# A change to a kernel

A Trainium2 kernel in raw Bass. Each change is traced through the code before it is run; then its result is given, and at the end why.

## The inputs

From the reference program:

~~~python
D_MODEL = 2048
BATCH = 1
SEQ = 256
DEPTH = 1
CHUNK = 64
Q_BLOCK = 128
MLA_HEADS = 8
MLA_Q_LORA = 512
MLA_KV_LORA = 256
MLA_NOPE = 128
MLA_ROPE = 64
MLA_V = 128
ROPE_THETA = 10000.0
FOX_HEADS = 8
FOX_HEAD_DIM = 128
D_FF = 4 * D_MODEL
EPS = 1e-6
OFF_CQ = 0
OFF_CKV = OFF_CQ + MLA_Q_LORA
OFF_KR = OFF_CKV + MLA_KV_LORA
OFF_FQ = OFF_KR + MLA_ROPE
OFF_FK = OFF_FQ + FOX_HEADS * FOX_HEAD_DIM
OFF_FV = OFF_FK + FOX_HEADS * FOX_HEAD_DIM
OFF_FF = OFF_FV + FOX_HEADS * FOX_HEAD_DIM
OFF_G = OFF_FF + FOX_HEADS
D_IN = OFF_G + 2 * D_MODEL
kernel_name = "hybrid_mla_fox_gated_block"
_drawn_inputs = setup_inputs
def setup_inputs(seed: int = 0) -> dict:
    key = jax.random.key(seed)
    ks = jax.random.split(key, 20)
    f32 = jnp.float32
    def w(k, shape, fan_in):
        return jax.random.normal(k, shape, f32) * (fan_in ** -0.5)
    def gain(k, shape):
        return 1.0 + 0.02 * jax.random.normal(k, shape, f32)
    return {
        "x": jax.random.normal(ks[0], (BATCH, SEQ, D_MODEL), f32),
        "attn_norm": gain(ks[1], (DEPTH, D_MODEL)),
        "w_in": w(ks[2], (DEPTH, D_MODEL, D_IN), D_MODEL),
        "fox_f_bias": jax.random.uniform(ks[3], (DEPTH, FOX_HEADS), f32, 1.0, 6.0),
        "q_norm": gain(ks[4], (DEPTH, MLA_Q_LORA)),
        "w_uq": w(ks[5], (DEPTH, MLA_Q_LORA, MLA_HEADS * (MLA_NOPE + MLA_ROPE)), MLA_Q_LORA),
        "kv_norm": gain(ks[6], (DEPTH, MLA_KV_LORA)),
        "w_ukv": w(ks[7], (DEPTH, MLA_KV_LORA, MLA_HEADS * (MLA_NOPE + MLA_V)), MLA_KV_LORA),
        "w_mla_branch": w(ks[8], (DEPTH, MLA_HEADS * MLA_V, D_MODEL), MLA_HEADS * MLA_V),
        "w_fox_branch": w(ks[9], (DEPTH, FOX_HEADS * FOX_HEAD_DIM, D_MODEL), FOX_HEADS * FOX_HEAD_DIM),
        "w_out": w(ks[10], (DEPTH, D_MODEL, D_MODEL), D_MODEL),
        "mlp_norm": gain(ks[11], (DEPTH, D_MODEL)),
        "w_up": w(ks[12], (DEPTH, D_MODEL, D_FF), D_MODEL),
        "w_down": w(ks[13], (DEPTH, D_FF, D_MODEL), D_FF),
        "final_norm": gain(ks[14], (D_MODEL,)),
    }
def setup_inputs(seed=0):
    import zlib
    import numpy as np
    out = dict(_drawn_inputs(seed))
    spreads = {}
    factors = {'attn_norm': 8.0, 'q_norm': 8.0, 'kv_norm': 8.0, 'mlp_norm': 9.471, 'final_norm': 7.739}
    for name, (base, spread) in spreads.items():
        noise = np.random.default_rng([zlib.crc32(name.encode()), seed]).standard_normal(out[name].shape)
        drawn = base * np.exp(spread * noise) if base else spread * noise
        out[name] = __import__('jax').numpy.asarray(drawn.astype(out[name].dtype))
    for name, factor in factors.items():
        out[name] = (out[name] * factor).astype(out[name].dtype)
    return out
~~~

## The kernel

This version passes the check below. Parts that the changes do not touch are left out, as marked.

~~~python
import math
from contextlib import ExitStack
import numpy as np
import concourse.bass as bass
from concourse import mybir
F32 = mybir.dt.float32
F32R = mybir.dt.float32r
ALU = mybir.AluOpType
ACT = mybir.ActivationFunctionType
AX = mybir.AxisListType
P = 128
D = 2048
T = 256
TB = T // P
CHUNK = 64
HEADS = 8
DH = 128
ROPE = 64
# ... lines 19 to 22 left out
KT = D // P
# ... lines 24 to 31 left out
SLABS, COLS = 4, 256
# ... lines 33 to 36 left out
FOX_SCALE = 1.0 / math.sqrt(DH)
MLA_SCALE = 1.0 / math.sqrt(DH + ROPE)
MASKED = -3.0e38
FF = ROPE
class Stage:
    def __init__(self, name, groups, units):
        self.name, self.groups, self.units = name, groups, units
        self.g0 = self.u0 = 0
# ... lines 45 to 61 left out
    for part in range(MLP_PARTS):
# ... lines 63 to 66 left out
        s.g0, s.u0 = g, u
# ... lines 68 to 70 left out
STAGES, N_GROUPS, N_UNITS = make_stages()
S = {s.name: s for s in STAGES}
assert N_UNITS % RING == 0
def make_due():
    due = [[] for _ in range(N_UNITS)]
    for s in STAGES:
        lead = RING if s.units > 1 else RING - 1
        for g in range(s.groups):
            last = s.u0 + (g // 2 if s.units == 0.5 else (g + 1) * s.units - 1)
            due[min(last + lead, N_UNITS - 1)].append((s, g))
    return due
DUE = make_due()
C_IDENT = 0
C_MASK_FOX = C_IDENT + P
# ... lines 85 to 92 stand in the diff
C_EPS = C_RIGHT_N + HEADS
C_COUNT = C_EPS + 1
G_ATTN = 0
G_Q = G_ATTN + KT
# ... lines 97 to 100 left out
G_COUNT = G_FBIAS + 1
def constants():
# ... lines 103 to 110 left out
    half = ROPE // 2
    inv = np.float32(1.0) / np.power(np.float32(ROPE_THETA),
                                     np.arange(0, ROPE, 2, dtype=np.float32) / np.float32(ROPE))
# ... lines 114 to 120 stand in the diff
        c[copy(n), C_LEFT + (0 if n >= 2 else 1)] = 1.0
        if n < 2:
            c[copy(n), C_RIGHT_M:C_RIGHT_M + HEADS] = -np.eye(HEADS)
# ... lines 124 to 127 left out
def program(nc, stream, x_t, consts, gains, out_t):
    sbuf0 = (nc.sbuf_base + 511) // 512 * 512
    kib = 1024
    def at(name, offset, *shape, dt=F32):
        return nc.alloc_sbuf_tensor_at(name, [P, *shape], dt, offset=sbuf0 + offset)
    raw = at("raw", 0, RING, SLABS, COLS)
    hl = at("hl", 16 * kib, RING, SLABS, 2, COLS, dt=F32R)
    H = 48 * kib
    o_fox = at("o_fox", H, HEADS, 2, T, dt=F32R)
    resid = at("resid", H, KT, T)
    o = H + 16 * kib
    cst = at("cst", o, C_COUNT)
    gain = at("gain", o + 8 * kib, G_COUNT)
# ... lines 141 to 150 stand in the diff
    x_hl = at("x_hl", A, KT, 2, T, dt=F32R)
    qn = at("qn", A, HEADS, T)
    kn = at("kn", A + 8 * kib, HEADS, T)
    v_mla = at("v_mla", A + 16 * kib, TB, HEADS * DH)
    qr = at("qr", A + 24 * kib, HEADS // 2, T)
    m_hl = at("m_hl", A, KT, 2, T, dt=F32R)
    B = A + 32 * kib
    fq = at("fq", B, HEADS, T)
    fk = at("fk", B + 8 * kib, HEADS, T)
    v_fox = at("v_fox", B + 16 * kib, TB, HEADS * DH)
    cq_hl = at("cq_hl", B + 24 * kib, KQ, 2, T, dt=F32R)
    o_mla = at("o_mla", B, HEADS, 2, T, dt=F32R)
# ... lines 163 to 169 stand in the diff
    gate = at("gate", C, 2 * KT, T)
    cq_z = at("cq_z", C, KQ, T)
# ... lines 172 to 178 left out
    ff_a = at("ff_a", C + 20 * kib, T)
    ff_b = at("ff_b", C + 21 * kib, T)
    ff_c = at("ff_c", C + 22 * kib, T)
    ff_hi = at("ff_hi", C + 23 * kib, T, dt=F32R)
    final_gain = at("final_gain", C, KT, T)
    final = at("final", C + 16 * kib, KT, T)
    hn_hl = at("hn_hl", C, KT, 2, T, dt=F32R)
    E = C + 32 * kib
    ckv_hl = at("ckv_hl", E, KKV, 2, T, dt=F32R)
    k_rope = at("k_rope", E + 4 * kib, 2, T)
# ... lines 189 to 195 stand in the diff
    ctx = ExitStack()
    with ctx:
        sem = lambda name: ctx.enter_context(nc.semaphore(name))
        bank = ctx.enter_context(nc.psum_tensor("bank", [P, 8, 512], F32))
# ... lines 200 to 202 left out
        halves_used = sem("halves_used")
        group_low = sem("group_low")
        group_out = sem("group_out")
        consts_in = sem("consts_in")
        gains_in = sem("gains_in")
# ... lines 208 to 214 stand in the diff
        tree = sem("tree")
# ... lines 216 to 229 stand in the diff
        bias_ready = sem("bias_ready")
        scored = sem("scored")
# ... lines 232 to 238 left out
        o_split = sem("o_split")
        gate_done = sem("gate_done")
        full_ready = sem("full_ready")
        full_hi = sem("full_hi")
        full_split = sem("full_split")
        relu_ready = sem("relu_ready")
        resid_done = sem("resid_done")
        resid_squared = sem("resid_squared")
        resid_summed = sem("resid_summed")
# ... lines 248 to 256 left out
        FULL0 = {"y_mla": 0}
        for i in range(MLP_PARTS):
            FULL0[f"up{i}"] = S["y_mla"].groups + i * FF_GROUPS
        X_NORM, Q_NORM, KV_NORM, MLP_NORM, LAST_NORM = range(5)
        NORMED0 = {Q_NORM: 0, KV_NORM: KQ // 2}
# ... lines 262 to 267 stand in the diff
                    body(g, g)
                return
            if (last - first) % 2:
                body(first, first)
                first += 1
# ... lines 273 to 275 left out
            elif last > first:
                with eng.Fori(0, (last - first) // 2) as i:
                    body(i * 2 + first, first)
                    body(i * 2 + (first + 1), first + 1)
        def slots_of(stage, g, j):
            if stage.units == 0.5:
                return [(stage.u0 + g // 2, (stage.u0 + j // 2) % RING)]
            n = stage.units
# ... lines 284 to 290 stand in the diff
                    if stage.units == 0.5 and j % 2:
                        return
# ... lines 293 to 296 left out
                first = LOOP_FROM.get(stage.name, 0)
# ... lines 298 to 301 left out
                if stage.name in ("cq", "fq", "y_fox"):
                    first = stage.groups
                last = stage.groups - (2 if stage is STAGES[-1] else 0)
                for g in range(min(first, stage.groups)):
                    turn(g, g)
                if first < last:
                    run(eng, stage, first, last, turn)
                    first = last
# ... lines 310 to 316 stand in the diff
        @block.sync
        def _(sp):
            for n in range(RING):
                sp.dma_start(x_in[:, 4 * n:4 * n + 4], x_t[:, 4 * n:4 * n + 4]).then_inc(x_loaded[n], 16)
                sp.dma_start(raw[:, n], stream[n]).then_inc(unit_loaded[n], 16)
            with sp.Fori(1, N_UNITS // RING) as turn:
                for k in range(RING):
                    sp.wait_ge(unit_split, turn * RING + (k + 1 - RING))
                    sp.dma_start(raw[:, k], stream[bass.ds(turn * RING + k, 1)].rearrange("a p s c -> p (a s) c"))\
                      .then_inc(unit_loaded[k], 16)
            for i in range(KT // 2):
                sp.wait_ge(final_done, i + 1)
                sp.dma_start(out_t[:, 2 * i:2 * i + 2], final[:, 2 * i:2 * i + 2]).then_inc(stored, 16)
# ... lines 330 to 342 stand in the diff
            nc.gpsimd.memset(right[:].bitcast(F32), 0.0).then_inc(zeroed, 1)
            for g in range(2):
                pool.wait_ge(qr_swapped, g + 1)
                table = lambda c: cst[:, c:c + T].unsqueeze(1).broadcast_to([P, 2, T])
                nc.gpsimd.tensor_tensor(qr_swap[:, g], qr_swap[:, g], table(C_SIN), ALU.mult).then_inc(pool_step, 1)
                nc.gpsimd.tensor_tensor(qr_z[:, g], qr_z[:, g], table(C_COS), ALU.mult).then_inc(pool_step, 1)
# ... lines 349 to 371 stand in the diff
                    pe.wait_ge(unit_split, n + 1)
                    slabs = range(SLABS)
                    if stage.units == 0.5:
                        slabs = range(2 * (j % 2), 2 * (j % 2) + 2)
                    if ready is not None:
                        ready(ui)
                    for s in slabs:
                        for sub in range(2 if narrow else 1):
                            x = moving(k)
                            first, end = k == 0, k == k_tiles - 1
                            for b in range(1 if narrow else 2):
                                ps = bank[:, b0 + b]
                                at_ = P * (sub if narrow else b)
                                if values:
# ... lines 386 to 388 left out
                                    last = nc.tensor.matmul(ps[:, T:], x[:, 1, tok], hl[:, slot, s, 0],
                                                            start=False, stop=end)
                                else:
                                    nc.tensor.matmul(ps, hl[:, slot, s, 0, at_:at_ + P],
                                                     x.rearrange("p h t -> p (h t)"), start=first, stop=False)
                                    last = nc.tensor.matmul(ps[:, T:], hl[:, slot, s, 1, at_:at_ + P], x[:, 0],
                                                            start=False, stop=end)
                            k += 1
                        if s % 2:
                            last.then_inc(halves_used, 1)
                assert k == k_tiles
            def x_ready(ui):
                pe.wait_ge(x_split, ui + 1)
            def x_ready_then_sum(ui):
# ... lines 403 to 412 stand in the diff
                    group(stage, g, j, lambda k: tile[:, k], k_tiles, **kw)
                run(pe, stage, first, last, body)
            def scores(i, branch):
                done = i + 4 * (branch == "mla")
                if done:
                    pe.wait_ge(max_ready, done)
# ... lines 419 to 422 left out
                for hh in range(2):
                    h = 2 * i + hh
                    for qs, ks, c0 in ((slice(0, P), slice(0, P), 0), (slice(P, T), slice(0, T), P)):
                        dst = bank[:, 4 + hh, c0:c0 + ks.stop]
# ... lines 427 to 467 left out
            plain(S["cq"], x_hl, KT, last=1, ready=x_ready)
            plain(S["cq"], x_hl, KT, first=1, ready=x_ready_then_sum)
            plain(S["ckv"], x_hl, KT)
# ... lines 471 to 483 stand in the diff
            attend(S["gates"], x_hl, KT, "fox")
            plain(S["gates"], x_hl, KT, first=8)
            pe.wait_ge(norm_split, KQ + KKV)
            plain(S["uq_nope"], cq_hl, KQ)
# ... lines 488 to 494 stand in the diff
                pe.wait_ge(o_split, HEADS // 2 + 2 * (ui + 1))
            plain(S["y_mla"], o_mla, HEADS, ready=mla_ready)
            def merged_ready(ui):
                pe.wait_ge(full_split, 2 * (ui + 1))
            plain(S["w_out"], m_hl, KT, ready=merged_ready)
            for i in range(MLP_PARTS):
# ... lines 501 to 513 stand in the diff
                act.wait_ge(unit_loaded[slot], (n - slot) * (16 // RING) + 16)
                if not isinstance(n, int) or n >= RING:
                    units_free(n)
                nc.scalar.activation(hl[:, slot, :, 0], raw[:, slot], ACT.Copy).then_inc(unit_hi, 1)
            def units_free(n):
                act.wait_ge(halves_used, n * 2 - 2 * (RING - 1))
            def low_half(stage, g, j):
                b0 = pair_of(stage, j)
                act.wait_ge(halves_used, halves_until(stage, g))
                if stage.g0 + j >= 2:
                    act.wait_ge(group_out, g + (stage.g0 - 1))
                scale = {"fq": FOX_SCALE, "uq_nope": MLA_SCALE, "uq_rope": MLA_SCALE}.get(stage.name, 1.0)
                n = 1 if stage.name == "krff" else 2
                nc.scalar.activation(part[:, (stage.g0 + j) % 2, 0:n], bank[:, b0:b0 + n, T:], ACT.Copy,
# ... lines 528 to 534 stand in the diff
                nc.scalar.activation(sq[:], resid[:, bass.ds(2 * g, 2)], ACT.Square).then_inc(resid_squared, 1)
            def resid_gain(g, dst, gcol, done):
                for b in range(2):
                    nc.scalar.activation(dst(bass.ds(2 * g + b, 1)), resid[:, bass.ds(2 * g + b, 1)], ACT.Copy,
                                         scale=gain[:, bass.ds(2 * g + (gcol + b), 1)]).then_inc(done, 1)
            def norm_his(norm, kt, src, dst, gcol):
                for k in range(kt):
                    if k % 2 == 0:
                        act.wait_ge(normed, NORMED0[norm] + k // 2 + 1)
                    nc.scalar.activation(dst[:, k, 0], src[:, k], ACT.Copy,
                                         scale=gain[:, gcol + k:gcol + k + 1]).then_inc(norm_hi, 1)
# ... lines 546 to 560 left out
            def out_hi(i):
                dst = o_fox if i < 4 else o_mla
                act.wait_ge(mixed, i + 1)
                h = 2 * (i % 4)
                nc.scalar.activation(dst[:, h:h + 2, 0], bank[:, 6].rearrange("p (h t) -> p h t", h=2),
                                     ACT.Copy).then_inc(o_hi, 1)
            def attention_step(step, pair0):
                if step == -1:
                    exps(pair0)
                elif step % 2 == 0:
                    prob_t_copy(pair0 + step // 2)
                    if step < 6:
# ... lines 573 to 600 stand in the diff
                    nc.scalar.activation(ckv_sq[:], ckv_z[:], ACT.Square).then_inc(squares_ready, 1)
                elif name == "fq" and g == 0:
                    root(Q_NORM, 4, Q_LORA)
# ... lines 604 to 616 stand in the diff
                    attention_step(g, 0)
                elif name == "gates":
                    act.wait_ge(scaled, g + stage.g0)
# ... lines 620 to 622 left out
                elif name == "uq_nope" and g == 0:
                    act.wait_ge(scaled, S["gates"].g0 + S["gates"].groups)
                    sigmoids(S["gates"].groups - 1)
                elif name == "ukv_v" and g == stage.groups - 1:
                    attention_step(-1, 4)
# ... lines 628 to 643 stand in the diff
        @block.vector
        def _(dve):
            steps = [0]
            def then_wait(ins):
                steps[0] += 1
                ins.then_inc(vec_step, 1)
                dve.wait_ge(vec_step, steps[0])
            def unit_to_lo(n, slot):
                dve.wait_ge(unit_hi, n + 1)
                nc.vector.tensor_tensor(hl[:, slot, :, 1], raw[:, slot], hl[:, slot, :, 0].bitcast(F32),
                                        ALU.subtract).then_inc(unit_split, 1)
            def high_half(stage, g, j):
# ... lines 656 to 668 stand in the diff
                final_dst = dst
                if name in FROM_X:
                    dst = total
                if name in ("fq", "uq_nope", "uq_rope"):
                    scale = FOX_SCALE if name == "fq" else MLA_SCALE
                    ins = nc.vector.scalar_tensor_tensor(dst, high, scale, low, ALU.mult, ALU.add)
                else:
                    ins = nc.vector.tensor_tensor(dst, high, low, ALU.add)
                ins.then_inc(group_out, 1)
                if name not in FROM_X:
                    return
                summed(stage, g)
# ... lines 681 to 687 stand in the diff
                    ins = nc.vector.tensor_tensor(final_dst, total, rstd_both(X_NORM), ALU.mult)
                ins.then_inc(scaled, 1)
                dve.wait_ge(scaled, g + (stage.g0 + 1))
            def rstd_both(norm):
# ... lines 692 to 703 stand in the diff
                dve.wait_ge(normed, NORMED0[norm] + kt // 2)
                for k in range(kt):
                    dve.wait_ge(norm_hi, SPLIT0[norm] + k + 1)
                    nc.vector.scalar_tensor_tensor(dst[:, k, 1], tmp[:, k], gain[:, gcol + k:gcol + k + 1],
                                                   dst[:, k, 0].bitcast(F32), ALU.mult,
                                                   ALU.subtract).then_inc(norm_split, 1)
            def sum_resid_squares(stage, g, i):
                n = g + (RESID0[stage.name] - (i * S["down0"].groups) + 1)
                dve.wait_ge(resid_squared, n)
                nc.vector.tensor_tensor(sq_sum[:, i], sq_sum[:, i], sq[:], ALU.add).then_inc(resid_summed, 1)
                dve.wait_ge(resid_summed, n)
# ... lines 715 to 718 left out
            def rotate_keys():
                r = slice(0, ROPE)
                then_wait(swap_halves(kr_swap, kr_z, ROPE))
                then_wait(nc.vector.tensor_tensor(kr_swap[r], kr_swap[r], cst[r, C_SIN:C_SIN + T], ALU.mult))
                then_wait(nc.vector.tensor_tensor(kr_z[r], kr_z[r], cst[r, C_COS:C_COS + T], ALU.mult))
                then_wait(nc.vector.tensor_tensor(k_rope[r, 0], kr_z[r], kr_swap[r], ALU.add))
                nc.vector.tensor_copy(k_rope[ROPE:, 1], k_rope[r, 0]).then_inc(rope_ready, 1)
            def forget_logits():
                f = slice(FF, P)
                then_wait(nc.vector.tensor_scalar(ff_a[f], kr_z[f], gain[f, G_FBIAS:G_FBIAS + 1], None, ALU.add))
                then_wait(nc.vector.scalar_tensor_tensor(ff_b[f], ff_a[f], -1.0, ff_a[f], ALU.mult, ALU.max))
                nc.vector.tensor_scalar(ff_a[f], ff_a[f], 0.0, None, ALU.min).then_inc(ff_abs, 1)
                dve.wait_ge(ff_abs, 1)
            def forget_sums():
# ... lines 733 to 739 stand in the diff
                nc.vector.tensor_tensor(ff_b[f], ff_c[f], hi, ALU.subtract)
                then_wait(nc.vector.tensor_scalar(ff_a[f], hi, cst[f, C_PART:C_PART + 1], None, ALU.mult))
                then_wait(nc.vector.scalar_tensor_tensor(ff_c[f], ff_b[f], cst[f, C_PART + 1:C_PART + 2], ff_a[f],
                                                         ALU.mult, ALU.add))
                then_wait(nc.vector.tensor_scalar(left[f], ff_c[f], cst[f, C_LEFT:C_LEFT + 1],
                                                  cst[f, C_LEFT + 1:C_LEFT + 2], ALU.mult, ALU.add))
            def bias_factor(i):
# ... lines 747 to 749 left out
                for hh in range(2):
                    h = 2 * i + hh
                    ins = nc.vector.tensor_scalar(right[f, hh], ff_c[f], cst[f, C_RIGHT_M + h:C_RIGHT_M + h + 1],
# ... lines 753 to 775 left out
            def out_lo(i):
                dst = o_fox if i < 4 else o_mla
                dve.wait_ge(o_hi, i + 1)
                h = 2 * (i % 4)
                nc.vector.tensor_tensor(dst[:, h:h + 2, 1], bank[:, 6].rearrange("p (h t) -> p h t", h=2),
                                        dst[:, h:h + 2, 0].bitcast(F32), ALU.subtract).then_inc(o_split, 1)
            def attention_step(step, pair0):
# ... lines 783 to 785 left out
                elif step % 2 == 0:
                    if step < 6:
                        maxima(pair0 + step // 2 + 1)
# ... lines 789 to 815 stand in the diff
                nc.vector.tensor_tensor(resid[:, two], resid[:, two], zsum[:], ALU.add).then_inc(resid_done, 1)
                dve.wait_ge(resid_done, g + (RESID0[stage.name] + 1))
                if stage.name == "w_out":
                    for b in range(2):
                        one = bass.ds(2 * g + b, 1)
                        dve.wait_ge(resid_hi, g * 2 + (b + 1))
                        ins = nc.vector.scalar_tensor_tensor(
                            hn_hl[:, one, 1], resid[:, one], gain[:, bass.ds(2 * g + (G_MLP + b), 1)],
                            hn_hl[:, one, 0].bitcast(F32), ALU.mult, ALU.subtract)
                    ins.then_inc(resid_split, 1)
# ... lines 826 to 844 stand in the diff
                    nc.vector.tensor_tensor(x_sq[:, k - 1], x_sq[:, k - 1], x_sq[:, k], ALU.add).then_inc(tree, 1)
                    if k == 3:
                        dve.wait_ge(tree, 2)
                        nc.vector.tensor_tensor(x_sq[:, 0], x_sq[:, 0], x_sq[:, 2],
                                                ALU.add).then_inc(squares_ready, 1)
            def take(stage, g, j):
# ... lines 851 to 873 stand in the diff
                    attention_step(-1, 0)
                elif name == "gates" and j < 8:
                    attention_step(g, 0)
                elif name == "uq_rope":
                    swap_queries(g)
# ... lines 879 to 899 stand in the diff
    at = [0]
    def columns(w, k_first=0, k_count=None):
        k_count = w.shape[0] // P if k_count is None else k_count
        w = w[k_first * P:(k_first + k_count) * P]
        groups = w.shape[1] // COLS
# ... lines 905 to 919 left out
    for first in (OFF_FQ, OFF_FK, OFF_FV):
# ... lines 921 to 959 left out
~~~

## The check

Each version is built for the chip and then run in the instruction-level simulator with its race detector on. The run must end, and the outputs must be finite and agree with the reference within bounds. A version can fail by a data race, a semaphore race, a deadlock, NaN or inf, wrong values, a read of memory that it has not written, or a refusal by the build. The simulator fills memory that was never written with NaN and refuses most reads of bytes that still belong to an earlier tile.

## Change 1, to the kernel above

~~~diff
--- before.py
+++ after.py
@@ -85,8 +85,8 @@
 C_MASK_MLA = C_MASK_FOX + 3 * P
 C_COS = C_MASK_MLA + 3 * P
 C_SIN = C_COS + T
-C_ONES = C_SIN + T
-C_PART = C_ONES + T
+C_ONE = C_SIN + T
+C_PART = C_ONE + 1
 C_LEFT = C_PART + 2
 C_RIGHT_M = C_LEFT + 2
 C_RIGHT_N = C_RIGHT_M + HEADS
@@ -114,7 +114,7 @@
     angle = (inv[p % half][:, None] * np.arange(T, dtype=np.float32)[None, :]).astype(np.float32)
     c[:, C_COS:C_COS + T] = np.cos(angle)
     c[:, C_SIN:C_SIN + T] = np.where(p % ROPE < half, -1.0, 1.0)[:, None] * np.sin(angle)
-    c[:, C_ONES:C_ONES + T] = 1.0
+    c[:, C_ONE] = 1.0
     copy = lambda n: slice(FF + n * HEADS, FF + (n + 1) * HEADS)
     for n in range(4):
         c[copy(n), C_PART + n % 2] = 1.0
@@ -141,10 +141,10 @@
     cols = at("cols", o + 8 * kib + 512, 4, 4)
     part = at("part", o + 9 * kib, 2, 2, T)
     zsum = at("zsum", o + 13 * kib, 2, T)
-    std = at("std", o + 15 * kib, 2, T)
+    pair_sum = at("pair_sum", o + 13 * kib, 2, 2, T)
     prob = at("prob", o + 19 * kib, 2, 3, P)
     prob_t = at("prob_t", o + 22 * kib, 2, 3, P)
-    full = at("full", o + 19 * kib, 2, T)
+    full = at("full", o + 19 * kib, 2, 2, T)
     relu = at("relu", o + 17 * kib, 2, T)
     assert C_COUNT * 4 <= 8 * kib and G_COUNT * 4 <= 512
     A = o + 25 * kib
@@ -163,7 +163,6 @@
     qr_z = at("qr_z", B + 16 * kib, 2, 2, T)
     qr_swap = at("qr_swap", B + 20 * kib, 2, 2, T)
     x_sq = at("x_sq", B, 4, 4, T)
-    x_gain = at("x_gain", B + 16 * kib, KT, T)
     u_hl = at("u_hl", A, D_FF // P // MLP_PARTS, 2, T, dt=F32R)
     C = B + 32 * kib
     x_in = at("x_in", C, KT, T)
@@ -189,7 +188,8 @@
     left = at("left", E + 6 * kib, T, dt=F32R)
     right = at("right", E + 7 * kib, 2, T, dt=F32R)
     rstd = at("rstd", E + 9 * kib, 5, T)
-    rstd_col = at("rstd_col", E + 14 * kib, TB)
+    std_col = at("std_col", E + 14 * kib, 5, TB)
+    rstd_col = at("rstd_col", E + 14 * kib + 64, 5, TB)
     sq = at("sq", E + 15 * kib, 2, T)
     sq_sum = at("sq_sum", E + 17 * kib, 2, 2, T)
     assert sbuf0 + E + 21 * kib <= nc.sbuf_usable_end, (sbuf0 + E + 21 * kib, nc.sbuf_usable_end)
@@ -208,7 +208,6 @@
         x_loaded = [sem(f"x_loaded{i}") for i in range(4)]
         resid_in = sem("resid_in")
         zeroed = sem("zeroed")
-        x_gained = sem("x_gained")
         x_hi = sem("x_hi")
         x_split = sem("x_split")
         x_squared = sem("x_squared")
@@ -216,14 +215,15 @@
         squares_ready = sem("squares_ready")
         squares_summed = sem("squares_summed")
         std_done = sem("std_done")
+        rstd_col_done = sem("rstd_col_done")
+        rstd_spread = sem("rstd_spread")
         rstd_ready = sem("rstd_ready")
-        rstd_turned = sem("rstd_turned")
         scaled = sem("scaled")
         normed = sem("normed")
         norm_hi = sem("norm_hi")
         norm_split = sem("norm_split")
         rope_ready = sem("rope_ready")
-        weighted = sem("weighted")
+        pair_used = sem("pair_used")
         ff_exp = sem("ff_exp")
         ff_ln = sem("ff_ln")
         ff_abs = sem("ff_abs")
@@ -262,6 +262,7 @@
         SPLIT0 = {Q_NORM: 0, KV_NORM: KQ}
         RESID0 = {"w_out": 0, "down0": S["w_out"].groups, "down1": 2 * S["w_out"].groups}
         FROM_X = ("cq", "ckv", "krff", "fq", "fk", "fv", "gates")
+        SHORT0, SHORT_GROUPS = S["uq_nope"].g0, S["y_fox"].g0 - S["uq_nope"].g0
         def run(eng, stage, first, last, body):
             if 2 * stage.units % RING:
                 for g in range(first, last):
@@ -284,7 +285,7 @@
             return [(g * n + (stage.u0 + k), (stage.u0 + j * n + k) % RING) for k in range(n)]
         def unit_index(stage, g, k):
             return stage.u0 + g // 2 if stage.units == 0.5 else stage.u0 + g * stage.units + k
-        LOOP_FROM = {"fk": 2, "gates": 10, "up0": 2}
+        LOOP_FROM = {"fk": 2, "gates": 10, "y_mla": 3, "up0": 2}
         def walk(eng, split, take):
             for stage in STAGES:
                 def turn(g, j, stage=stage):
@@ -310,7 +311,19 @@
                 for g in range(first, stage.groups):
                     turn(g, g)
         def pair_of(stage, j):
+            n = stage.g0 + j - SHORT0
+            if 0 <= n < SHORT_GROUPS:
+                return 2 * (n % 4)
             return 2 * ((stage.g0 + j) % 2)
+        assert pair_of(S['ukv_v'], 0) == 4
+        def wait_for_banks(pe, stage, g, j):
+            n = stage.g0 + j - SHORT0
+            if 2 <= n < 4:
+                pe.wait_ge(o_split, HEADS // 2)
+            elif 4 <= n < SHORT_GROUPS:
+                pe.wait_ge(group_out, g + (stage.g0 - 3))
+            elif stage.g0 + j >= 2:
+                pe.wait_ge(group_out, g + (stage.g0 - 1))
         def halves_until(stage, g):
             halves = int(2 * stage.units)
             return g * halves + (int(2 * stage.u0) + halves)
@@ -330,13 +343,8 @@
             sp.wait_ge(stored, 16 * (KT // 2))
         @block.gpsimd
         def _(pool):
+            pool.wait_ge(x_loaded[2], 16)
             pool.dma_start(cst[:], consts).then_inc(consts_in, 16)
-            pool.wait_ge(gains_in, 16)
-            for i in range(4):
-                q = slice(4 * i, 4 * i + 4)
-                pool.wait_ge(x_loaded[i], 16)
-                g4 = gain[:, G_ATTN + 4 * i:G_ATTN + 4 * i + 4].unsqueeze(2).broadcast_to([P, 4, T])
-                nc.gpsimd.tensor_tensor(x_gain[:, q], x_in[:, q], g4, ALU.mult).then_inc(x_gained, 1)
             nc.gpsimd.memset(sq_sum[:], 0.0).then_inc(zeroed, 1)
             nc.gpsimd.memset(k_rope[:], 0.0).then_inc(zeroed, 1)
             nc.gpsimd.memset(left[:].bitcast(F32), 0.0).then_inc(zeroed, 1)
@@ -349,23 +357,48 @@
                 pool.wait_ge(pool_step, 2 * (g + 1))
                 nc.gpsimd.tensor_tensor(qr[:, 2 * g:2 * g + 2], qr_z[:, g], qr_swap[:, g],
                                         ALU.add).then_inc(rope_ready, 1)
+            pool.wait_ge(gate_done, S["gates"].groups)
+            for g in range(S["y_fox"].groups):
+                gs = slice(KT + 2 * g, KT + 2 * g + 2)
+                pool.wait_ge(group_out, S["y_fox"].g0 + g + 1)
+                nc.gpsimd.tensor_tensor(gate[:, gs], gate[:, gs], pair_sum[:, g % 2], ALU.mult).then_inc(pair_used, 1)
             pool.wait_ge(halves_used, halves_until(S["y_fox"], S["y_fox"].groups - 1))
             pool.dma_start(resid[:], x_t).then_inc(resid_in, 16)
+            done = S["y_fox"].groups
+            pool.wait_ge(pair_used, done)
+            for g in range(S["y_mla"].groups):
+                pool.wait_ge(group_out, S["y_mla"].g0 + g + 1)
+                gs = slice(2 * g, 2 * g + 2)
+                nc.gpsimd.tensor_tensor(gate[:, gs], gate[:, gs], pair_sum[:, g % 2], ALU.mult).then_inc(pair_used, 1)
+                pool.wait_ge(pair_used, done + g + 1)
+                if g >= 2:
+                    pool.wait_ge(full_split, g - 1)
+                nc.gpsimd.tensor_tensor(full[:, g % 2], gate[:, gs], gate[:, KT + 2 * g:KT + 2 * g + 2],
+                                        ALU.add).then_inc(full_ready, 1)
         @block.tensor
         def _(pe):
             def norm_sum(norm, b, tiles):
-                if norm in (MLP_NORM, LAST_NORM):
-                    pe.wait_ge(resid_summed, (norm - MLP_NORM + 1) * S["w_out"].groups)
-                else:
+                if norm == MLP_NORM:
+                    pe.wait_ge(resid_summed, S["w_out"].groups)
+                elif norm != LAST_NORM:
                     pe.wait_ge(squares_ready, norm + 1)
-                for i, tile in enumerate(tiles):
-                    last = nc.tensor.matmul(bank[:, b, 0:T], cst[:, C_ONES:C_ONES + P], tile,
-                                            start=i == 0, stop=i == len(tiles) - 1)
+                for tb in range(TB):
+                    for i, tile in enumerate(tiles):
+                        if norm == LAST_NORM and tb == 0 and i in (0, 2):
+                            pe.wait_ge(resid_summed, 2 * S["w_out"].groups - 1 + i // 2)
+                        last = nc.tensor.matmul(bank[:, b, T + tb:T + tb + 1], tile[:, tb * P:tb * P + P],
+                                                cst[:, C_ONE:C_ONE + 1], start=i == 0, stop=i == len(tiles) - 1)
                 last.then_inc(squares_summed, 1)
+            def spread(norm, b):
+                pe.wait_ge(rstd_col_done, norm + 1)
+                for tb in range(TB):
+                    last = nc.tensor.matmul(bank[:, b, tb * P:tb * P + P],
+                                            rstd_col[:, norm, tb:tb + 1].broadcast_to([P, P]),
+                                            cst[:, C_IDENT:C_IDENT + P], start=True, stop=True)
+                last.then_inc(rstd_spread, 1)
             def group(stage, g, j, moving, k_tiles, values=False, narrow=False, ready=None):
                 b0 = pair_of(stage, j)
-                if stage.g0 + j >= 2:
-                    pe.wait_ge(group_out, g + (stage.g0 - 1))
+                wait_for_banks(pe, stage, g, j)
                 k = 0
                 units = slots_of(stage, g, j)
                 for ui, (n, slot) in enumerate(units):
@@ -403,10 +436,19 @@
                 if ui == 2:
                     pe.wait_ge(consts_in, 16)
                     norm_sum(X_NORM, 4, [x_sq[:, 0, k] for k in range(4)])
+                elif ui == 3:
+                    spread(X_NORM, 4)
+            def spread_q_kv(ui):
+                if ui == 3:
+                    spread(Q_NORM, 4)
+                    spread(KV_NORM, 5)
             def resid_ready(ui):
                 pe.wait_ge(resid_split, 2 * (ui + 1))
                 if ui == 3:
                     norm_sum(MLP_NORM, 4, [sq_sum[:, 0, k] for k in range(2)])
+            def spread_mlp(ui):
+                if ui == 3:
+                    spread(MLP_NORM, 4)
             def plain(stage, tile, k_tiles, first=0, last=None, **kw):
                 last = stage.groups if last is None else last
                 def body(g, j):
@@ -471,13 +513,10 @@
             plain(S["krff"], x_hl, KT, narrow=True)
             plain(S["fq"], x_hl, KT, last=1)
             pe.wait_ge(rstd_ready, X_NORM + 1)
-            for tb in range(TB):
-                last = nc.tensor.transpose(bank[:, 7, tb * P:tb * P + P], rstd[:, X_NORM, tb * P:tb * P + P],
-                                           cst[:, C_IDENT:C_IDENT + P])
-            last.then_inc(rstd_turned, 1)
             norm_sum(Q_NORM, 4, [cq_sq[:, k] for k in range(KQ)])
             norm_sum(KV_NORM, 5, [ckv_sq[:, k] for k in range(KKV)])
-            plain(S["fq"], x_hl, KT, first=1)
+            plain(S["fq"], x_hl, KT, first=1, last=2, ready=spread_q_kv)
+            plain(S["fq"], x_hl, KT, first=2)
             plain(S["fk"], x_hl, KT)
             plain(S["fv"], x_hl, KT, values=True)
             pe.wait_ge(scaled, S["fk"].g0 + S["fk"].groups)
@@ -488,7 +527,7 @@
             plain(S["uq_rope"], cq_hl, KQ)
             plain(S["ukv_k"], ckv_hl, KKV)
             plain(S["ukv_v"], ckv_hl, KKV, values=True)
-            pe.wait_ge(group_out, S["ukv_k"].g0 + S["ukv_k"].groups)
+            pe.wait_ge(group_out, S["ukv_v"].g0 + 1)
             pe.wait_ge(o_split, HEADS // 2)
             attend(S["y_fox"], o_fox, HEADS, "mla")
             def mla_ready(ui):
@@ -501,13 +540,15 @@
                 up = S[f"up{i}"]
                 if i == 0:
                     plain(up, hn_hl, KT, last=1, ready=resid_ready)
-                    plain(up, hn_hl, KT, first=1)
+                    plain(up, hn_hl, KT, first=1, last=2, ready=spread_mlp)
+                    plain(up, hn_hl, KT, first=2)
                 else:
                     plain(up, hn_hl, KT)
                 def hidden_ready(ui, base=FULL0[f"up{i}"]):
                     pe.wait_ge(full_split, base + 2 * (ui + 1))
                 plain(S[f"down{i}"], u_hl, D_FF // P // MLP_PARTS, ready=hidden_ready)
-            norm_sum(LAST_NORM, 4, [sq_sum[:, 1, k] for k in range(2)])
+            norm_sum(LAST_NORM, 4, [sq_sum[:, 1, k] for k in range(2)] + [sq[:, k] for k in range(2)])
+            spread(LAST_NORM, 5)
         @block.scalar
         def _(act):
             def unit_to_hi(n, slot):
@@ -528,7 +569,7 @@
                                      scale=scale).then_inc(group_low, 1)
             def root(norm, b, d):
                 act.wait_ge(squares_summed, norm + 1)
-                nc.scalar.activation(std[:, norm % 2], bank[:, b, 0:T], ACT.Sqrt, scale=1.0 / d,
+                nc.scalar.activation(std_col[:, norm], bank[:, b, T:T + TB], ACT.Sqrt, scale=1.0 / d,
                                      bias=cst[:, C_EPS:C_EPS + 1]).then_inc(std_done, 1)
             def square_resid(stage, g):
                 act.wait_ge(resid_done, g + (RESID0[stage.name] + 1))
@@ -573,28 +614,33 @@
                         exps(pair0 + step // 2 + 1)
                 else:
                     out_hi(pair0 + step // 2)
-            def value_hi(stage, g, dst):
+            def value_hi(stage, g, j, dst):
                 f = g + FULL0[stage.name]
                 if stage.name != "y_mla":
                     act.wait_ge(relu_ready, f + (1 - FULL0["up0"]))
-                    nc.scalar.activation(full[:], relu[:], ACT.Square).then_inc(full_ready, 1)
+                    nc.scalar.activation(full[:, j % 2], relu[:], ACT.Square).then_inc(full_ready, 1)
                 act.wait_ge(full_ready, f + 1)
-                nc.scalar.activation(dst[:, bass.ds(2 * g, 2), 0], full[:], ACT.Copy).then_inc(full_hi, 1)
+                nc.scalar.activation(dst[:, bass.ds(2 * g, 2), 0], full[:, j % 2], ACT.Copy).then_inc(full_hi, 1)
             act.dma_start(gain[:], gains).then_inc(gains_in, 16)
+            act.wait_ge(gains_in, 16)
             def split(stage, g, j, k):
                 if stage.name == "cq" and g == 0:
-                    act.wait_ge(x_gained, k + 1)
-                    nc.scalar.activation(x_hl[:, 4 * k:4 * k + 4, 0], x_gain[:, 4 * k:4 * k + 4],
-                                         ACT.Copy).then_inc(x_hi, 1)
+                    act.wait_ge(x_loaded[k], 16)
+                    for i in range(4 * k, 4 * k + 4):
+                        nc.scalar.activation(x_hl[:, i, 0], x_in[:, i], ACT.Copy,
+                                             scale=gain[:, G_ATTN + i:G_ATTN + i + 1]).then_inc(x_hi, 1)
                 elif stage.name == "cq":
                     nc.scalar.activation(x_sq[:, k], x_in[:, 4 * k:4 * k + 4], ACT.Square).then_inc(x_squared, 1)
+                elif stage.name == "up0" and j == 1 and k == 2:
+                    root(MLP_NORM, 4, D)
                 unit_to_hi(*slots_of(stage, g, j)[k])
             def take(stage, g, j):
                 name = stage.name
                 if name == "cq" and g == 0:
                     act.wait_ge(consts_in, 16)
                     root(X_NORM, 4, D)
-                low_half(stage, g, j)
+                if stage is not STAGES[-1] or j < stage.groups - 1:
+                    low_half(stage, g, j)
                 if name == "ckv":
                     act.wait_ge(scaled, S["krff"].g0)
                     nc.scalar.activation(cq_sq[:], cq_z[:], ACT.Square).then_inc(squares_ready, 1)
@@ -604,13 +650,14 @@
                     root(KV_NORM, 5, KV_LORA)
                 elif name == "fq" and g == 1:
                     norm_his(Q_NORM, KQ, cq_n, cq_hl, G_Q)
+                elif name == "fq" and g == 2:
                     norm_his(KV_NORM, KKV, ckv_n, ckv_hl, G_KV)
-                elif name == "fq" and g == 3:
+                elif name == "fk" and g == 0:
                     act.wait_ge(ff_abs, 1)
                     nc.scalar.activation(ff_c[FF:], ff_b[FF:], ACT.Exp, scale=-1.0).then_inc(ff_exp, 1)
                     act.wait_ge(ff_exp, 1)
                     nc.scalar.activation(ff_b[FF:], ff_c[FF:], ACT.Ln,
-                                         bias=cst[FF:, C_ONES:C_ONES + 1]).then_inc(ff_ln, 1)
+                                         bias=cst[FF:, C_ONE:C_ONE + 1]).then_inc(ff_ln, 1)
                 elif name == "fv" and j == stage.groups - 1:
                     attention_step(-1, 0)
                 elif name == "gates" and j < 8:
@@ -628,16 +675,20 @@
                 elif name == "y_fox":
                     attention_step(g, 4)
                 elif name == "y_mla":
-                    value_hi(stage, g, m_hl)
+                    if j:
+                        value_hi(stage, g - 1, j - 1, m_hl)
+                    if j == stage.groups - 1:
+                        value_hi(stage, g, j, m_hl)
                 elif name == "w_out":
                     square_resid(stage, g)
                     resid_gain(g, lambda k: hn_hl[:, k, 0], G_MLP, resid_hi)
                 elif name.startswith("up"):
-                    if name == "up0" and j == 0:
-                        root(MLP_NORM, 4, D)
-                    value_hi(stage, g, u_hl)
+                    value_hi(stage, g, j, u_hl)
                 elif name == "down1":
-                    square_resid(stage, g)
+                    if j < stage.groups - 1:
+                        square_resid(stage, g)
+                    else:
+                        act.wait_ge(resid_done, RESID0[name] + g + 1)
                     resid_gain(g, lambda k: final_gain[:, k], G_FINAL, gain_done)
             walk(act, split, take)
             root(LAST_NORM, 4, D)
@@ -656,13 +707,16 @@
                 b0 = pair_of(stage, j)
                 dve.wait_ge(group_low, g + (stage.g0 + 1))
                 low, name = part[:, (stage.g0 + j) % 2], stage.name
+                merging = {"y_fox": 0, "y_mla": S["y_fox"].groups}.get(name)
+                if merging is not None and merging + j >= 2:
+                    dve.wait_ge(pair_used, g + (merging - 1))
                 two = bass.ds(2 * g, 2)
                 dst = {"cq": lambda: cq_z[:, two], "ckv": lambda: ckv_z[:, two],
                        "krff": lambda: kr_z[:], "fq": lambda: fq[:, two], "fk": lambda: fk[:, two],
                        "fv": lambda: v_fox[:, :, bass.ds(COLS * g, COLS)], "gates": lambda: gate[:, two],
                        "uq_nope": lambda: qn[:, two], "uq_rope": lambda: qr_z[:, g],
                        "ukv_k": lambda: kn[:, two],
-                       "ukv_v": lambda: v_mla[:, :, bass.ds(COLS * g, COLS)]}.get(name, lambda: zsum[:])()
+                       "ukv_v": lambda: v_mla[:, :, bass.ds(COLS * g, COLS)]}.get(name, lambda: zsum[:] if merging is None else pair_sum[:, j % 2])()
                 high, total = bank[:, b0:b0 + 2, 0:T], zsum[:]
                 if name == "krff":
                     high, low, total = bank[:, b0, 0:T], low[:, 0], zsum[:, 0]
@@ -681,7 +735,7 @@
                 if name == "fv":
                     for tb in range(TB):
                         ins = nc.vector.tensor_scalar(v_fox[:, tb, bass.ds(COLS * g, COLS)], zsum[:, tb],
-                                                      rstd_col[:, tb:tb + 1], None, ALU.mult)
+                                                      rstd_col[:, X_NORM, tb:tb + 1], None, ALU.mult)
                 elif name == "krff":
                     ins = nc.vector.tensor_tensor(final_dst, total, rstd[:, X_NORM], ALU.mult)
                 else:
@@ -692,12 +746,16 @@
                 return rstd[:, norm].unsqueeze(1).broadcast_to([P, 2, T])
             def reciprocal_rms(norm):
                 dve.wait_ge(std_done, norm + 1)
-                nc.vector.reciprocal(rstd[:, norm], std[:, norm % 2]).then_inc(rstd_ready, 1)
+                nc.vector.reciprocal(rstd_col[:, norm], std_col[:, norm]).then_inc(rstd_col_done, 1)
+            def take_rstd(norm):
+                dve.wait_ge(rstd_spread, norm + 1)
+                nc.vector.tensor_copy(rstd[:, norm], bank[:, 5 if norm == KV_NORM else 4, 0:T])\
+                  .then_inc(rstd_ready, 1)
                 dve.wait_ge(rstd_ready, norm + 1)
             def summed(stage, g):
                 dve.wait_ge(group_out, g + (stage.g0 + 1))
             def norm(norm, kt, src, tmp, dst, gcol):
-                reciprocal_rms(norm)
+                take_rstd(norm)
                 for j in range(kt // 2):
                     nc.vector.tensor_tensor(tmp[:, 2 * j:2 * j + 2], src[:, 2 * j:2 * j + 2], rstd_both(norm),
                                             ALU.mult).then_inc(normed, 1)
@@ -733,7 +791,7 @@
                 f = slice(FF, P)
                 dve.wait_ge(ff_ln, 1)
                 then_wait(nc.vector.tensor_tensor(ff_a[f], ff_a[f], ff_b[f], ALU.subtract))
-                then_wait(nc.vector.tensor_tensor_scan(ff_c[f], cst[f, C_ONES:C_ONES + T], ff_a[f], 0.0,
+                then_wait(nc.vector.tensor_tensor_scan(ff_c[f], cst[f, C_ONE:C_ONE + 1].broadcast_to([P - FF, T]), ff_a[f], 0.0,
                                                        ALU.mult, ALU.add))
                 then_wait(nc.vector.tensor_copy(ff_hi[f], ff_c[f]))
                 hi = ff_hi[f].bitcast(F32)
@@ -789,27 +847,15 @@
                         normalize(pair0 + step // 2 + 1)
                 else:
                     out_lo(pair0 + step // 2)
-            def value_lo(stage, g, dst):
+            def value_lo(stage, g, j, dst):
                 f = g + FULL0[stage.name]
                 dve.wait_ge(full_hi, f + 1)
-                nc.vector.tensor_tensor(dst[:, bass.ds(2 * g, 2), 1], full[:],
+                nc.vector.tensor_tensor(dst[:, bass.ds(2 * g, 2), 1], full[:, j % 2],
                                         dst[:, bass.ds(2 * g, 2), 0].bitcast(F32),
                                         ALU.subtract).then_inc(full_split, 1)
             def swap_queries(g):
                 summed(S["uq_rope"], g)
                 swap_halves(qr_swap[:, g], qr_z[:, g], P).then_inc(qr_swapped, 1)
-            def fox_gated(g):
-                summed(S["y_fox"], g)
-                gs = slice(KT + 2 * g, KT + 2 * g + 2)
-                then_wait(nc.vector.tensor_tensor(gate[:, gs], gate[:, gs], zsum[:], ALU.mult))
-            def merge(g):
-                summed(S["y_mla"], g)
-                nc.vector.tensor_tensor(zsum[:], zsum[:], gate[:, bass.ds(2 * g, 2)], ALU.mult).then_inc(weighted, 1)
-                dve.wait_ge(weighted, g + 1)
-                nc.vector.tensor_tensor(full[:], zsum[:], gate[:, bass.ds(2 * g + KT, 2)],
-                                        ALU.add).then_inc(full_ready, 1)
-                dve.wait_ge(full_ready, g + 1)
-                value_lo(S["y_mla"], g, m_hl)
             def add_resid(stage, g):
                 summed(stage, g)
                 two = bass.ds(2 * g, 2)
@@ -826,19 +872,31 @@
                     sum_resid_squares(stage, g, 0)
                 elif stage.name == "down1":
                     sum_resid_squares(stage, g, 1)
-            def hidden(stage, g):
+            def last_resid(stage, g):
+                b0 = pair_of(stage, g)
+                two = slice(2 * g, 2 * g + 2)
+                dve.wait_ge(halves_used, halves_until(stage, g))
+                then_wait(nc.vector.tensor_tensor(zsum[:], bank[:, b0:b0 + 2, 0:T], resid[:, two], ALU.add))
+                nc.vector.tensor_tensor(resid[:, two], zsum[:], bank[:, b0:b0 + 2, T:], ALU.add).then_inc(resid_done, 1)
+                dve.wait_ge(resid_done, RESID0[stage.name] + g + 1)
+                nc.vector.tensor_tensor(sq[:], resid[:, two], resid[:, two], ALU.mult).then_inc(resid_summed, 1)
+            def hidden(stage, g, j):
                 summed(stage, g)
                 f = g + FULL0[stage.name]
                 nc.vector.scalar_tensor_tensor(relu[:], zsum[:], 0.0, rstd_both(MLP_NORM), ALU.max,
                                                ALU.mult).then_inc(relu_ready, 1)
                 dve.wait_ge(relu_ready, f + (1 - FULL0["up0"]))
-                value_lo(stage, g, u_hl)
+                value_lo(stage, g, j, u_hl)
             def split(stage, g, j, k):
                 if stage.name == "cq" and g == 0:
-                    q = slice(4 * k, 4 * k + 4)
-                    dve.wait_ge(x_hi, k + 1)
-                    nc.vector.tensor_tensor(x_hl[:, q, 1], x_gain[:, q], x_hl[:, q, 0].bitcast(F32),
-                                            ALU.subtract).then_inc(x_split, 1)
+                    for i in range(4 * k, 4 * k + 4):
+                        dve.wait_ge(x_hi, i + 1)
+                        ins = nc.vector.scalar_tensor_tensor(
+                            x_hl[:, i, 1], x_in[:, i], gain[:, G_ATTN + i:G_ATTN + i + 1],
+                            x_hl[:, i, 0].bitcast(F32), ALU.mult, ALU.subtract)
+                    ins.then_inc(x_split, 1)
+                elif stage.name == "up0" and j == 1 and k == 2:
+                    reciprocal_rms(MLP_NORM)
                 unit_to_lo(*slots_of(stage, g, j)[k])
                 if stage.name == "cq" and g == 1 and k in (1, 3):
                     dve.wait_ge(x_squared, k + 1)
@@ -851,23 +909,27 @@
                 name = stage.name
                 if name == "cq" and g == 0:
                     reciprocal_rms(X_NORM)
-                elif name == "y_fox" and g == 0:
-                    dve.wait_ge(gate_done, S["gates"].groups)
+                    take_rstd(X_NORM)
                 elif name == "w_out" and j == 0:
                     dve.wait_ge(resid_in, 16)
+                if stage is STAGES[-1] and j == stage.groups - 1:
+                    last_resid(stage, g)
+                    return
                 high_half(stage, g, j)
                 if name == "krff":
                     dve.wait_ge(consts_in, 16)
                     dve.wait_ge(zeroed, 4)
                     rotate_keys()
+                elif name == "fq" and g == 0:
+                    reciprocal_rms(Q_NORM)
+                    reciprocal_rms(KV_NORM)
                 elif name == "fq" and g == 1:
                     norm(Q_NORM, KQ, cq_z, cq_n, cq_hl, G_Q)
+                elif name == "fq" and g == 2:
                     norm(KV_NORM, KKV, ckv_z, ckv_n, ckv_hl, G_KV)
-                elif name == "fq" and g == 2:
+                elif name == "fq" and g == 3:
                     forget_logits()
-                elif name == "fk" and j == 0:
-                    dve.wait_ge(rstd_turned, 1)
-                    then_wait(nc.vector.tensor_copy(rstd_col[:], bank[:, 7, 0:T:P]))
+                elif name == "fk" and g == 1:
                     forget_sums()
                     bias_factor(0)
                 elif name == "fv" and j == stage.groups - 1:
@@ -879,21 +941,25 @@
                 elif name == "ukv_v" and g == stage.groups - 1:
                     attention_step(-1, 4)
                 elif name == "y_fox":
-                    fox_gated(g)
                     attention_step(g, 4)
                 elif name == "y_mla":
-                    merge(g)
+                    if j:
+                        value_lo(stage, g - 1, j - 1, m_hl)
+                    if j == stage.groups - 1:
+                        value_lo(stage, g, j, m_hl)
                 elif name in RESID0:
                     add_resid(stage, g)
                 elif name.startswith("up"):
                     if name == "up0" and j == 0:
-                        reciprocal_rms(MLP_NORM)
-                    hidden(stage, g)
+                        take_rstd(MLP_NORM)
+                    hidden(stage, g, j)
             walk(dve, split, take)
             reciprocal_rms(LAST_NORM)
+            dve.wait_ge(rstd_spread, LAST_NORM + 1)
             for k in range(0, KT, 2):
                 dve.wait_ge(gain_done, k + 2)
-                nc.vector.tensor_tensor(final[:, k:k + 2], final_gain[:, k:k + 2], rstd_both(LAST_NORM),
+                nc.vector.tensor_tensor(final[:, k:k + 2], final_gain[:, k:k + 2],
+                                        bank[:, 5, 0:T].unsqueeze(1).broadcast_to([P, 2, T]),
                                         ALU.mult).then_inc(final_done, 1)
 def pack_stream(w_in, w_uq, w_ukv, w_mla_branch, w_fox_branch, w_out, w_up, w_down):
     stream = np.empty((N_UNITS, P, SLABS, COLS), w_in.dtype)
~~~

### Trace

1. Hunks in order.
 - Constants: `C_ONES` (T columns) becomes `C_ONE` (one column).
 - SBUF: `std` goes; `pair_sum` [2,2,T] at o+13K; `full` doubles at o+19K; `x_gain` goes; `std_col` and `rstd_col` are [5,TB] at E+14K and +64 B.
 - Semaphores: `x_gained`, `rstd_turned`, `weighted` go; `rstd_col_done`, `rstd_spread`, `pair_used` come.
 - Walk: `"y_mla": 3`; `pair_of` gives four bank pairs to the short stages; `wait_for_banks`.
 - Pool: drops the gain products, takes over both gate products and the merge.
 - PE: `norm_sum` gives token columns T, T+1 of a bank; `spread` turns them into rows; the transpose goes.
 - ACT: gain scaling in `split`, column `root`, `full[:, j % 2]`, lagged `value_hi`, no low half for the last group.
 - DVE: `take_rstd`, lagged `value_lo`, `last_resid`, the KV norm and forget gates moved by a group, final product from bank 5.

2. Space. `pair_sum` is 4 KiB, 13K to 17K: the bytes of `zsum` plus the old `std`; `relu` starts at 17K. `full` covers 19K to 23K, over `prob` and the first KiB of `prob_t`. `std_col` takes 40 bytes, `rstd_col` starts at 64, both under `sq` at E+15K. Nothing grows past an assert.

3. Does `full` overwrite live `prob_t`? Pool's first write follows `group_out` for y_mla group 0. That group's matmuls passed `mla_ready` at ui 0 and 1, so `o_split` was 6 and then 8. All mixing was finished by then, which closes it.

4. `norm_sum`: stationary `tile[:, tb*P:...]`, moving a column of ones, so out[m,0] sums the squares of token m. tb=1 starts with start=True and clears the bank's bits, yet tb=0's column is complete and the Trainium skill's PSUM page says only bits are cleared, not data. `spread`: stationary is rstd repeated over columns, moving is the identity, so every output row n-th entry is rstd[n]. Both are fp32. The values match what `rstd` held before.

5. X norm. PE in cq group 1: ui 2 sums into bank 4, ui 3 spreads after `rstd_col_done` 1. ACT's `root` and DVE's `reciprocal_rms` sit in take(cq,0), due at unit 3+4=7. Could DVE block in `take_rstd` before unit 7 is split, while PE waits `unit_split` 8? The visible head of `turn` and the lead of RING fit split-then-take; the lines between are left out. On that order PE passes ui 3 and the chain squares_summed 1, std_done 1, rstd_col_done 1, rstd_spread 1, rstd_ready 1 runs without a cycle.

6. Q and KV. PE waits `rstd_ready` 1 before reusing bank 4. Sums follow fq group 0; ACT roots both in take(fq,0), DVE inverts both there; PE spreads at fq group 1, ui 3, into banks 4 and 5. `take_rstd(Q)` is in take fq 1, `take_rstd(KV)` in fq 2, with `norm_his` moved alike. Scores into banks 4 and 5 come after `scaled` for fk, issued later by DVE. Counters reach 2 and 3 in that order on every semaphore.

7. MLP norm. Summed in up0 group 0 at ui 3 after `resid_summed` 8; root and reciprocal at split j=1, k=2; spread at group 1, ui 3; taken in take(up0,0) at the eighth unit. up0 loops from 2, so j of 0 and 1 occur once. No cycle.

8. Last norm. `resid_summed` reaches 15 after down1 group 6, and `last_resid` makes it 16; PE waits 15 for `sq_sum`, 16 for `sq`. ACT skips writing `sq` for group 7, and DVE had waited `resid_squared` for group 6, so `sq` has one writer in flight. `last_resid` waits for all `halves_used`; each of its instructions has at most one PSUM input. Group 7 never raises `group_out` or `group_low`, and nothing later waits on either. Final reads bank 5 after `rstd_spread` 5.

9. Short stages. g0 of uq_nope is 32 (2+1+1+4+4+4+16). n=0 takes bank 0, waiting for 31; n=1 bank 2, waiting for 32; n=2 and 3 take 4 and 6 after `o_split` 4; n=4 waits 33, exactly group n=0. ukv_v has n=10..13: banks 4, 6, 0, 2, matching the assert. Attention for MLA waits only `group_out` of n=10, so are banks 6 and 7 (n=11) still unread? Scores touch 4 and 5; what fills 6 and 7 needs normalised `prob`, which DVE makes in or after take of the last ukv_v group, behind its drain of n=11. y_fox group 0 (index 46, bank 0) waits 45, covering n=12. Closed.

10. Pool merging. y_fox j=2 waits `pair_used` 1, j=7 waits 6; y_mla j=0 waits 7, that is y_fox 0..6, the last user of slot 0. Pool waits `pair_used` 8 before reading the fox half of `gate`. `full` slot g%2 waits `full_split` g-1, the split of g-2. DVE high_half of y_mla 2 wants 9, Pool's product for group 0, which needs no later DVE step. w_out writes `zsum`, alias of `pair_sum[:, 0]`, only after matmuls gated by `full_split` 8, so Pool is finished.

11. The lag in y_mla: the last group's value is handled under `if j == stage.groups - 1`. Is j ever 7? `run` from 3 to 8 peels body(3,3), leaving four. The branch ahead of `elif last > first` is left out. But `fv`, four groups of four units, has `j == stage.groups - 1` too and the attention start hangs on it in passing code. Start 3 is the smallest start leaving four after the peel. Left-out lines decide whether j=7 occurs.

12. Drain of that lag: take of group 7 falls due at w_out's fourth unit, and PE waits 2, 4, 6, 8 at ui 0..3. Group 5's split comes in take 6 at the second unit, group 7's at the fourth. No wait is ahead of its source.

13. Gains: ACT waits `gains_in` and `x_loaded[k]`; DVE's reads follow `x_hi` up to i+1 (16 in all). `cq_z` over `x_in` is written after `x_squared` 4. `rstd_col` in fv follows `rstd_spread`. The scan's ones operand is [64, 256], partitions 64 up like the others.

14. No fault follows from the printed lines. The riskiest access is the final pair of y_mla, depending on j reaching 7. Forecast: a pass, with a hang as the alternative.

Verdict before the run: it passes the check (chance of passing: 80 in 100).

### Result

The version passed the check.

## Why change 1 passed

A near version failed with a data race:

~~~text
PsumBankConflict: PSUM bank conflict (core 0): PE WRITE(bank) and the earlier Activation READ(bank) both use PSUM bank 4, partitions 0-31, and nothing orders them: the earlier instruction is Activation instruction #255 and engine PE is only synchronized with Activation instructions through #253.
Prior Instruction I-4728 : ACT Activation wait:S[group_out]>=41 out=[dt.float32@part_56_set:[[1024, 128], [1, 512]]] in=[dt.float32@bank_set+2304:[[4096, 128], [512, 2], [1, 256]], 0, 1, 0] func=ActivationFunctionType.Copy  update:S[group_low]++1
[cut]
~~~

From that version to this one:

~~~diff
--- before.py
+++ after.py
@@ -316,4 +316,5 @@
                 return 2 * (n % 4)
             return 2 * ((stage.g0 + j) % 2)
+        assert pair_of(S['ukv_v'], 0) == 4
         def wait_for_banks(pe, stage, g, j):
             n = stage.g0 + j - SHORT0
@@ -527,5 +528,5 @@
             plain(S["ukv_k"], ckv_hl, KKV)
             plain(S["ukv_v"], ckv_hl, KKV, values=True)
-            pe.wait_ge(group_out, S["ukv_k"].g0 + S["ukv_k"].groups)
+            pe.wait_ge(group_out, S["ukv_v"].g0 + 1)
             pe.wait_ge(o_split, HEADS // 2)
             attend(S["y_fox"], o_fox, HEADS, "mla")
@@ -639,5 +640,6 @@
                     act.wait_ge(consts_in, 16)
                     root(X_NORM, 4, D)
-                low_half(stage, g, j)
+                if stage is not STAGES[-1] or j < stage.groups - 1:
+                    low_half(stage, g, j)
                 if name == "ckv":
                     act.wait_ge(scaled, S["krff"].g0)
@@ -876,7 +878,5 @@
                 dve.wait_ge(halves_used, halves_until(stage, g))
                 then_wait(nc.vector.tensor_tensor(zsum[:], bank[:, b0:b0 + 2, 0:T], resid[:, two], ALU.add))
-                dve.wait_ge(group_low, stage.g0 + g + 1)
-                nc.vector.tensor_tensor(resid[:, two], zsum[:], part[:, (stage.g0 + g) % 2],
-                                        ALU.add).then_inc(resid_done, 1)
+                nc.vector.tensor_tensor(resid[:, two], zsum[:], bank[:, b0:b0 + 2, T:], ALU.add).then_inc(resid_done, 1)
                 dve.wait_ge(resid_done, RESID0[stage.name] + g + 1)
                 nc.vector.tensor_tensor(sq[:], resid[:, two], resid[:, two], ALU.mult).then_inc(resid_summed, 1)
~~~

The easiest place to break is the hand-over of banks 4 and 5 from projection groups to MLA scores. With `return 2 * (n % 4)`, the first `ukv_v` group (index 42, n = 10) accumulates in bank 4. The scores of `attend(S["y_fox"], o_fox, HEADS, "mla")` then write `bank[:, 4 + hh, ...]`. In the kernel before the change, group 42 used the pair at bank 0, so the wait before the scores did not have to cover this.

The near version still waited for `S["ukv_k"].g0 + S["ukv_k"].groups`, 38 + 4 = 42, which covers groups 0 to 41 only. Its message fits. The Activation read waits `group_out` >= 41, which is `low_half`'s `g + (stage.g0 - 1)` for group 42. Offset 2304 is 4 * 512 + 256, the low half of bank 4. The PE write is likely the MLA score, as the message cuts off before its pair.

The version here waits `group_out` >= `S["ukv_v"].g0 + 1` = 43. DVE raises that count only after `dve.wait_ge(group_low, ...)` for group 42, so both the ACT read and DVE's own read are over. `assert pair_of(S['ukv_v'], 0) == 4` ties the wait to the bank.

The rule is that two engines may not touch the same PSUM bank in the same 32 partitions with nothing ordering them; it comes from the message and the Trainium skill's PSUM page. No chip run is shown.

The trace in hindsight. Step 9 decided it: it placed n = 10 in bank 4 and matched it to the new wait, though it asked about banks 6 and 7 and did not spell out that 43 covers the bank 4 drain.

A false phrase, in step 9: "waits only `group_out` of n=10". The next line also waits `pe.wait_ge(o_split, HEADS // 2)`, that is 4, and `scores` waits `max_ready`.

Steps 5, 9 (banks 6 and 7) and 11 rested on left-out lines. The pass settles, in the simulator, that `y_mla` reaches j = 7 and that the X norm chain does not deadlock. Step 14 named the `y_mla` tail as the riskiest place; the near run points to bank 4 instead.

To carry over. When a change remaps which PSUM banks a stage's groups use, recompute every fixed wait that guards the next user of those banks: find the group that last drains the bank and check that the count includes it.
